# A change to a kernel

A Trainium2 kernel in raw Bass. Each change is traced through the code before it is run; then its result is given, and at the end why.

## The inputs

From the reference program:

~~~python
D_MODEL = 1024
BATCH = 1
SEQ = 256
DEPTH = 2
GRID_W = 64
CTX_LEN = 256
N_MIXERS = 4
EPS = 1e-6
ROPE_THETA = 10000.0
Q_BLOCK = 128
FNET_GROUPS = 8
FNET_GROUP_DIM = D_MODEL // FNET_GROUPS
DIFF_HEAD_DIM = 64
DIFF_HEADS = D_MODEL // (2 * DIFF_HEAD_DIM)
HGRN_EXPAND = 128
HGRN_HEADS = D_MODEL // HGRN_EXPAND
HGRN_HEAD_V = D_MODEL // HGRN_HEADS
HGRN_FORGET_DIM = HGRN_HEADS * HGRN_EXPAND
HGRN_CHUNK = 64
GQA_HEAD_DIM = 128
GQA_Q_HEADS = D_MODEL // GQA_HEAD_DIM
GQA_KV_HEADS = 2
GQA_GROUP = GQA_Q_HEADS // GQA_KV_HEADS
D_FF = -(-8 * D_MODEL // (3 * 256)) * 256
N_FNET_LAYERS = len(range(0, DEPTH, N_MIXERS))
N_DIFF_LAYERS = len(range(1, DEPTH, N_MIXERS))
N_HGRN_LAYERS = len(range(2, DEPTH, N_MIXERS))
N_GQA_LAYERS = len(range(3, DEPTH, N_MIXERS))
DEPTH_2 = 1
D_MIX = D_MODEL
D_LRU = D_MIX // 2
LRU_HEADS = 8
LRU_HEAD_DIM = D_LRU // LRU_HEADS
CONV_WIDTH = 4
LRU_C = 8.0
D_GLA = D_MIX - D_LRU
GLA_HEADS = 4
GLA_DV = D_GLA // GLA_HEADS
TOP_K = 2
def setup_inputs(seed=0):
    out = dict(first_inputs(seed))
    for name, value in second_inputs(seed + 1).items():
        if name != "x":
            out[name + "_2"] = value
    return out
def setup_inputs(seed=0):
    import zlib
    import numpy as np
    out = dict(_drawn_inputs(seed))
    spreads = {}
    factors = {'diff_q_gain': 3.458,
     'diff_k_gain': 4.78,
     'lru_br_2': 18.485,
     'lru_bi_2': 3.961,
     'gla_ba_2': 8.0,
     'b_coarse_2': 8.0,
     'b_fine_2': 8.0,
     'diff_subln_gain': 2.671}
    for name, (base, spread) in spreads.items():
        noise = np.random.default_rng([zlib.crc32(name.encode()), seed]).standard_normal(out[name].shape)
        drawn = base * np.exp(spread * noise) if base else spread * noise
        out[name] = __import__('jax').numpy.asarray(drawn.astype(out[name].dtype))
    for name, factor in factors.items():
        out[name] = (out[name] * factor).astype(out[name].dtype)
    return out
~~~

## The kernel

This version passes the check below. Parts that the changes do not touch are left out, as marked.

~~~python
import math
from contextlib import ExitStack
import numpy as np
import concourse.bass as bass
from concourse import mybir
F32 = mybir.dt.float32
F32R = mybir.dt.float32r
I32 = mybir.dt.int32
U32 = mybir.dt.uint32
ALU = mybir.AluOpType
ACT = mybir.ActivationFunctionType
AX = mybir.AxisListType.X
P = 128
D = 1024
KC = 8
# ... lines 16 to 24 left out
BW = 2048
RING = 4
RING2 = 18
FRONT_BLOCKS, FRONT_SLOT = 24, 18
# ... lines 29 to 34 left out
NCOL = 0
# ... lines 36 to 42 stand in the diff
    KAT[_n] = (NCON, NCON + _k)
    NCON += _k
NE_COLS, NO_COLS = 258, 254
# ... lines 46 to 49 left out
for _n, _k in ROPE:
# ... lines 51 to 56 left out
NSM = 0
for _n, _k in SMALL:
    SAT[_n] = (NSM, NSM + _k)
    NSM += _k
SETS = [(layer, s) for layer in range(3) for s in range(3)]
DIN = (0, 4, 1, 5, 2, 6, 3, 7, 8, 9, 10, 11)
WIN = (0, 1, 4, 5, 6, 7, 2, 3, 8, 9)
SPLIT = [("fnet", b) for b in range(4)]
# ... lines 65 to 68 left out
SPLIT += [("win", b) for b in WIN] + [("wout", b) for b in range(4)]
BLK = {t: m for m, t in enumerate(SPLIT)}
def width(tag):
# ... lines 72 to 89 stand in the diff
    STREAM += [("ada", 2, _s, k) for (_s, k), where in WEIGHED.items() if _t == where[0]]
MOE = []
# ... lines 92 to 96 left out
EARLY = {("win", WIN[5]): 0, ("win", WIN[6]): 1}
STREAM = [x for t in STREAM for x in [t] + ([MOE[EARLY[t]]] if t in EARLY else [])] + MOE[len(EARLY):]
PLACE = {t: n for n, t in enumerate(STREAM)}
NBLK = len(STREAM)
# ... lines 101 to 113 left out
        self.sem, self.value, self.count, self.total = sem, {}, 0, len(events)
# ... lines 115 to 117 left out
    def at(self, *name):
        return self.sem, self.value[name]
    def up(self, *name):
        self.count += 1
        assert self.value[name] == self.count, name
        return self.sem, 1
# ... lines 124 to 127 left out
        self.sem, self.count = sem, 0
    def up(self):
        self.count += 1
        return self.sem, 1
    def now(self):
        return self.sem, self.count
def program(nc, wblk, cols_d, cons_d, small_d, wa2_d, xin_d, xnat_d, dft_d, wny_d, rope_d, out_d):
    ctx = ExitStack()
    with ctx:
# ... lines 137 to 140 left out
        def signal(name, events):
            return Signal(sem(name), events)
# ... lines 143 to 149 left out
        tmp = sb("tmp", [P, 4, L2])
        mod = sb("mod", [P, 3, 96])
        amod = sb("amod", [P, 80])
        pick = sb("pick", [P, 2, 32])
# ... lines 154 to 168 left out
        fold = own("fold", [P, 2, BW])
# ... lines 170 to 200 left out
        att = own("att", [P, 15872])
# ... lines 202 to 224 left out
        bank = [twin[i // 2][:, (i % 2) * 512:(i % 2 + 1) * 512] for i in range(8)]
# ... lines 226 to 233 left out
        cact = part(small, NSM, 2, KC, 32)
        arow = part(small, NSM + 512, 512)
# ... lines 236 to 242 left out
        def col(name, i=0, n=1):
            a = CAT[name][0] + i
            return cols[:, a:a + n]
        def con(name):
            return cons[:, KAT[name][0]:KAT[name][1]]
# ... lines 248 to 255 left out
        ident, ones = con("ident"), con("ones")
# ... lines 257 to 260 left out
        NORM_MOD = ((0, 0), (0, 3), (1, 0), (1, 3), (2, 0), (2, 3), None)
# ... lines 262 to 266 left out
                NORM_A[r, s] = amod[:, o:o + 8]
# ... lines 268 to 275 stand in the diff
        s_dft, s_small, s_wa2, s_out = sem("dft_landed"), sem("small_landed"), sem("wa2_landed"), sem("out_stored")
        s_rope_in = sem("rope_landed")
# ... lines 278 to 280 left out
        FILL = [14, 15, SMALL_SLOT, 7, 8, 9, 10, 11, 12, 13, 6, TMP_SLOT] + [(NPRE + i) % RING for i in range(RING)] + [4, 5]
        slots, landings, uses, earlier = {}, {}, {}, {}
        for n, tag in enumerate(STREAM):
            if tag in MOE:
                slot = FILL[MOE.index(tag) % RING2]
            elif n < FRONT_BLOCKS:
                slot = (0, 1, 2, 3, FRONT_SLOT, FRONT_SLOT + 1, FRONT_SLOT + 2, FRONT_SLOT + 3)[n % 8]
            else:
                slot = sum(t not in MOE for t in STREAM[:n]) % RING
            slots[n], earlier[n], uses[slot] = slot, uses.get(slot, (None, 0))[0], (tag, uses.get(slot, (None, 0))[1] + 1)
            landings[n] = uses[slot][1]
        def landed(tag):
            n = PLACE[tag]
            return s_ring[slots[n]], 16 * landings[n]
        def block_of(tag):
            slot = slots[PLACE[tag]]
            if slot == SMALL_SLOT:
                return small[:, NSM - 1024:NSM + 1024]
            if slot >= FRONT_SLOT:
                return front[:, slot - FRONT_SLOT, :]
# ... lines 301 to 307 stand in the diff
            source = fold[:, m % 2, r] if SPLIT[m][0] == "fnet" else block_of(SPLIT[m])[:, r]
            return source, whi[:, m % 2, r], wlo[:, m % 2, r]
        events = []
        for m, t in enumerate(SPLIT):
# ... lines 312 to 329 left out
            events += mine
        s_wmm = signal("weight_products", events)
        s_cond = signal("conditions_ready", [("c0",), ("c2",)])
# ... lines 333 to 349 stand in the diff
        s_sql = signal("squares_last", [(r,) for r in range(1, 5)])
# ... lines 351 to 357 left out
        s_xroot = signal("token_roots", [(0,)])
# ... lines 359 to 372 stand in the diff
        s_sil = signal("ffn_gates", [(ly, bp, m) for ly in range(2) for bp in range(11) for m in range(2)])
# ... lines 374 to 461 left out
        ada_sums = [tmp.rearrange("p a n -> p (a n)"), stage_sum[0][:, :]]
# ... lines 463 to 470 left out
        EVEN, ODD = slice(0, NE_COLS), slice(NE_COLS, L2)
# ... lines 472 to 474 left out
        evens = fs.rearrange("p t n -> p (t n)")[:, 0:2 * NE_COLS].rearrange("p (j n) -> p j n", j=2)
        def streams(v):
            return v.rearrange("p (s n) -> p s n", s=2)
        def turned_rows(n):
            return bank[{0: 7, 6: 5}.get(n, 6)]
        def unit_turned(u):
            return bank[7 if u == 11 else 4 if u % 2 else 6]
        def fnet_bank(c):
            return bank[(c + 4) % 5]
# ... lines 484 to 535 left out
        causal = con("causal").bitcast(U32)
# ... lines 537 to 540 left out
        iota, slot_row, tri = con("iota"), con("slot"), con("tri")
# ... lines 542 to 569 left out
        def low_parts(e, m):
            e.wait_ge(*s_lov.at(m, 3))
# ... lines 572 to 581 stand in the diff
                slot = slots[n]
                if slot == SMALL_SLOT:
                    e.wait_ge(*s_xp.at("wi", 1))
                    e.wait_ge(*s_adat.at(8))
                elif slot < RING:
                    used(earlier[n])
                elif slot in (14, 15):
                    e.wait_ge(*s_adam.at("rows", slot - 8))
# ... lines 590 to 598 left out
            for n, tag in enumerate(STREAM):
# ... lines 600 to 606 left out
                if tag not in LAST:
                    e.dma_start(block_of(tag)[:, 0:w], wblk[n, :, 0:w]).then_inc(landed(tag)[0], 16)
                elif LAST.index(tag) % 2:
                    for depth in range(2):
                        r = slice(depth * BW // 2, (depth + 1) * BW // 2)
# ... lines 612 to 618 stand in the diff
                    e.dma_start(wa2[:, :], wa2_d).then_inc(s_wa2, 16)
# ... lines 620 to 633 left out
        def pe(e):
            def warm(n, b):
                constants_only(e, n, b)
            def ada_rows(n, ks):
                layer, s = SETS[n]
                for k in ks:
                    tag = ("ada", layer, s, k)
                    w = block_of(tag)
                    e.wait_ge(*landed(tag))
                    if k == 0 and n:
                        e.wait_ge(*s_arow.at(n - 1))
# ... lines 645 to 656 stand in the diff
                t.then_inc(*s_adam.up("sum", n))
            def last_sum(n):
                e.wait_ge(*s_adw.at(n, 7))
                for g in range(4):
                    t = e.matmul(bank[7][32 * g:32 * g + 32, :], pick[:, 0, :], last_sums[n][:, g * 512:(g + 1) * 512],
                                 start=False, stop=True, skip_group_check=True)
                t.then_inc(*s_adam.up("sum", n))
# ... lines 664 to 672 stand in the diff
                e.wait_ge(*s_sqm.at(r))
                e.matmul(bank[SUM_BANK[r]][:, 0:n], ones, NORM_SQ[r][:, 0, 0:n], start=True, stop=False)
                for c in range(MERGED[r][-1] + 1, KC - 1):
# ... lines 676 to 678 left out
                e.matmul(bank[SUM_BANK[r]][:, 0:n], ones, NORM_SQ[r][:, KC - 1, 0:n], start=False, stop=True).then_inc(*s_sum.up(r))
# ... lines 680 to 733 left out
            def fnet_chunk(c):
# ... lines 735 to 739 left out
                for k in range(KC):
# ... lines 741 to 745 left out
                    for n, (x, y) in enumerate(((0, yh), (0, yl), (1, yh))):
                        e.matmul(out[:, r], ws[x][:, k, m * P:(m + 1) * P], y[:, i, r], start=k == 0 and n == 0, stop=k == KC - 1 and n == 2,
                                 skip_group_check=True)
# ... lines 749 to 762 left out
            ada_cols(0)
            spectrum(5, (1,))
# ... lines 765 to 791 stand in the diff
            def first_products(layer, ws, x):
# ... lines 793 to 801 left out
            def ffn(layer, around, after_chunk, after_block):
# ... lines 803 to 808 left out
                first = [parts(("fin", layer, 0), KC), None]
# ... lines 810 to 853 left out
                for half in range(2):
                    for kb in range(6):
# ... lines 856 to 867 left out
                        for kk in range(0 if layer and half and kb == 5 else kn):
# ... lines 869 to 888 left out
                            if k < FC - 1:
# ... lines 890 to 903 stand in the diff
# ... lines 904 to 1375 left out
        def pe_dense(e):
# ... lines 1377 to 1387 left out
            def all_tokens(p, name):
                for kh in range(2):
                    for i in range(2):
# ... lines 1391 to 1393 left out
                        for kk in range(4):
                            for f in range(4):
# ... lines 1396 to 1403 left out
                                t = e.matmul(bank[4 + 2 * i + f // 2][:, (f % 2) * L:(f % 2 + 1) * L], w[:, kk, f * P:(f + 1) * P],
                                             hM[:, 4 * kh + kk, 0:L], start=kh == 0 and kk == 0 and f % 2 == 0, stop=kh == 1 and kk == 3,
                                             skip_group_check=True)
                        t.then_inc(*s_rel.up(*tag))
            def up(p):
                for i in range(2):
                    x = 2 * p + i
                    e.wait_ge(*d_selv.at(x))
                    e.wait_ge(*d_cta.at("comb"))
                    if p:
                        e.wait_ge(*d_hid.at(2 * p - 2, 3))
                    e.matmul(bank[4 + i][:, 0:L], selb[0:NE, :], combT[0:NE, :], start=True, stop=True).then_inc(*d_selp.up(x))
                all_tokens(p, "eg")
                all_tokens(p, "eu")
            def down(p):
                for half in range(2):
                    for i in range(2):
# ... lines 1421 to 1426 left out
                        for q in range(4):
                            for k in range(4):
                                if q == 0 and half == 0:
                                    e.wait_ge(*d_hw.at(x, k))
                                t = e.matmul(acc(4 * half + q), w[:, k, q * P:(q + 1) * P], hide[:, p % 2, i, k, :],
                                             start=p == 0 and i == 0 and q % 2 == 0 and k == 0, stop=p == NP - 1 and i == 1 and k == 3,
                                             skip_group_check=True)
# ... lines 1434 to 1440 left out
        def act(e):
            at = [0]
            def split(upto):
                while at[0] < min(upto, 4 * len(SPLIT)):
# ... lines 1445 to 1452 stand in the diff
                        if m >= 2:
                            e.wait_ge(*s_wmm.at("done", m - 2))
                    e.activation(hi, w, ACT.Copy).then_inc(*s_hi.up(m, h))
# ... lines 1456 to 1462 stand in the diff
                ready(c)
                e.activation(NORM_SQ[r][:, c, 0:n], xT[:, c, 0:n], ACT.Square).then_inc(*s_sqa.up(r, c))
            def squares(r, ready, cs):
# ... lines 1466 to 1473 left out
            def high(r, between={}):
                layer, chunk6 = NORM_MOD[r]
                dst = NORM_DST[r] if r == 5 else NORM_DST[r][0]
                for c in range(KC):
                    split(between.get(c, 0))
                    for s, (a, b) in enumerate(NORM_STREAMS[r]):
                        if c == 0:
                            e.wait_ge(*modulated(layer, s, chunk6))
                        e.wait_ge(*s_ny.at(r, c, s))
                        e.activation(dst[:, c, a:b], NORM_SQ[r][:, c, a:b], ACT.Identity, bias=modcol(layer, s, chunk6, c)).then_inc(*s_nh.up(r, c, s))
# ... lines 1484 to 1499 left out
            e.activation(cact[:, 0, :, 0:2], col("cond0", 0, 16).rearrange("p (k s) -> p k s", s=2), ACT.Silu).then_inc(*s_cond.up("c0"))
            e.activation(cact[:, 1, :, 0:1], col("cond2", 0, 8).rearrange("p (k s) -> p k s", s=1), ACT.Silu).then_inc(*s_cond.up("c2"))
# ... lines 1502 to 1504 left out
            def scale_spectrum(c):
                e.wait_ge(*s_d1.at(c))
                for s in range(2):
# ... lines 1508 to 1514 stand in the diff
                e.activation(yh[:, i, :], spectrum_bank[i][:, :], ACT.Copy).then_inc(*s_d2h.up(i))
# ... lines 1516 to 1534 stand in the diff
                def high_pair(half, k):
                    e.wait_ge(*s_hid.at(layer, k))
                    before = k - nsp if k >= nsp else FC - 1 - (FC - 1 - k) % nsp
                    if k >= nsp:
                        e.wait_ge(*s_wmm.at("fout", layer, half, before))
                    elif half and before < FC - 1:
                        e.wait_ge(*s_wmm.at("fout", layer, 0, before))
# ... lines 1542 to 1544 left out
                if layer:
                    squares(3, ready, (6,))
                e.preload_act_table_set(LN_EXP)
# ... lines 1548 to 1556 stand in the diff
                        if layer:
# ... lines 1558 to 1576 left out
                for half in range(2):
                    pairs_done = 0 if half else nsp
                    for kb in range(6):
                        kn = 4 if kb < 5 else 2
                        m = BLK["fout", layer, half, kb]
                        for kk in range(kn):
                            while pairs_done < min(FC, 4 * kb + kk + nsp):
                                high_pair(half, pairs_done)
                                pairs_done += 1
# ... lines 1586 to 1592 stand in the diff
                    a = 2 * (j - 8)
# ... lines 1594 to 1600 stand in the diff
            split(4 * (BLK["din", DIN[1]] + 1))
            root(2)
            high(2)
# ... lines 1604 to 1889 left out
        def pool(e):
            e.memset(cact[:, :, :, :], 0.0).then_inc(*s_zero.up("cact"))
            e.memset(wny, 0.0).then_inc(*s_zero.up("wny"))
            e.memset(eps, EPS).then_inc(*s_zero.up("eps"))
            e.memset(pick[:, 0, 0:1], 1.0)
            e.memset(pick[:, 0, 1:32], 0.0)
# ... lines 1896 to 1908 stand in the diff
            e.wait_ge(*s_tab.at("scaled"))
            for i, name in enumerate(("qgain", "kgain")):
# ... lines 1911 to 1951 left out
        def dve(e):
            at = [0]
            def split(upto):
                while at[0] < min(upto, 4 * len(SPLIT)):
                    m, h = divmod(at[0], 4)
                    at[0] += 1
# ... lines 1958 to 1985 stand in the diff
                tag, n = ("ada", 2, s, k), 6 + s
                w, c, total = block_of(tag), cact[:, 1, k, 0:1], last_sums[6 + s]
                e.wait_ge(*landed(tag))
# ... lines 1989 to 1998 left out
            def square(r, c, ready):
                n = NORM_N[r]
                ready(c)
                t = e.tensor_tensor(NORM_SQ[r][:, c, 0:n], xT[:, c, 0:n], xT[:, c, 0:n], ALU.mult)
                t.then_inc(*(s_sqv.up(r, c) if c < KC - 1 else s_sql.up(r)))
            def merge(r, cs):
                n, sq = NORM_N[r], NORM_SQ[r]
                for c in cs:
                    e.wait_ge(*(s_sqa if c in ACT_SQUARES[r] else s_sqv).at(r, c))
                    if c == 1:
                        e.wait_ge(*s_sqa.at(r, 0))
                    else:
                        e.wait_ge(*own_v.now())
                    e.tensor_tensor(sq[:, 0, 0:n], sq[:, 0, 0:n], sq[:, c, 0:n], ALU.add).then_inc(*(s_sqm.up(r) if c == MERGED[r][-1] else own_v.up()))
# ... lines 2013 to 2015 left out
            def gains(r):
                layer, chunk6 = NORM_MOD[r]
# ... lines 2018 to 2026 left out
            def normed(r, after_six=lambda: None, between={}):
# ... lines 2028 to 2031 left out
                def low(c):
                    layer, chunk6 = NORM_MOD[r]
# ... lines 2034 to 2057 left out
            e.tensor_tensor(wnl[:, :], wny, wnh[:, :].bitcast(F32), ALU.subtract).then_inc(*s_fnv.up("weights"))
            mods(0)
# ... lines 2060 to 2069 stand in the diff
                e.wait_ge(*s_fnv.at("joined", c))
                for s in range(2):
                    r = slice(s * L, (s + 1) * L)
                    e.scalar_tensor_tensor(xT[:, c, r], tmp[:, c % 4, r], modcol(0, s, 2, c), xT[:, c, r], ALU.mult, ALU.add).then_inc(*s_fnx.up(c, s))
            def scale_spectrum(c):
                e.wait_ge(*s_d1.at(c))
                for s in range(2):
# ... lines 2077 to 2083 stand in the diff
                shift = mod[:, 0, :].rearrange("p (s x) -> p s x", s=2)[:, :, c:c + 1]
                e.scalar_tensor_tensor(Z[:, c, :, 127:128], shift, math.sqrt(2.0), Z[:, c, :, 127:128], ALU.mult, ALU.add).then_inc(*s_dc.up(c))
# ... lines 2086 to 2097 stand in the diff
                e.wait_ge(*s_d2h.at(i))
                e.tensor_tensor(yl[:, i, :], spectrum_bank[i][:, :], yh[:, i, :].bitcast(F32), ALU.subtract).then_inc(*s_fnv.up("low", i))
# ... lines 2100 to 2126 stand in the diff
                ns = n // L
                nsp = NSP[layer]
                hid, hsp, sil = FHID[layer], FHSP[layer], FSIL[layer]
                def low_pair(half, k):
                    e.wait_ge(*s_hph.at(layer, half, k))
                    e.tensor_tensor(hsp[:, k % nsp, 1, 0:n], hid[:, k, 0:n], hsp[:, k % nsp, 0, 0:n].bitcast(F32),
                                    ALU.subtract).then_inc(*s_hpl.up(layer, half, k))
                if layer == 0:
                    gains(1)
                second = 4 * BLK["fin", layer, 1]
                if layer:
# ... lines 2138 to 2144 stand in the diff
                        split(4 * (BLK["fin", layer, 2 * bp + what] + 2))
# ... lines 2146 to 2163 left out
                for half in range(2):
                    pairs_done = 2 if half else nsp
                    for kb in range(6):
# ... lines 2167 to 2175 left out
                        if kb == 5:
                            for q in range(4):
# ... lines 2178 to 2181 left out
                                for s in range(ns):
                                    r = slice(s * L, (s + 1) * L)
                                    e.scalar_tensor_tensor(xT[:, c, r], bank[c % 6][:, r], modcol(layer, s, 5, c), xT[:, c, r],
                                                           ALU.mult, ALU.add).then_inc(*s_fx.up(layer, c, s))
                                after_add(c)
            def ada_fin(p, m):
# ... lines 2188 to 2200 stand in the diff
                if j == 10 and kk in (1, 2):
                    merge(2, (1, 2) if kk == 1 else (3,))
                if (j, kk) == (10, 3):
                    gains(2)
            def added0(c):
                if c == 7:
                    square(2, 7, lambda c: e.wait_ge(*s_fx.at(0, c, 1)))
            e.wait_ge(*s_zero.at("cact"))
            ffn(0, None, ada_fin, ada_fout, added0)
            second = 4 * BLK["din", DIN[1]]
# ... lines 2211 to 2217 left out
            e.tensor_reduce(lcol[:, 0:2], tiny[:, 0:128].rearrange("p (a b) -> p a b", a=2), AX, ALU.add).then_inc(*s_lam.up("sum"))
# ... lines 2219 to 2702 left out
def constants():
    f = np.zeros((P, NCON), np.float32)
    def put(name, a):
        f[:, KAT[name][0]:KAT[name][1]] = np.asarray(a, np.float64).reshape(P, -1)
# ... lines 2707 to 2718 left out
    put("slot", np.tile(np.arange(64) + 1, (P, 1)))
    put("tri", np.triu(np.ones((P, P)), 1))
    put("iota", np.tile(np.arange(8) - 99.0, (P, 1)))
    sel = np.zeros((P, 8))
# ... lines 2723 to 2728 stand in the diff
    row = np.repeat(np.arange(L // 64, dtype=np.float32), 64)
# ... lines 2730 to 2733 left out
def kernel(**inputs):
# ... lines 2735 to 2749 left out
    def folded(b):
        rows = np.zeros((2, KC, 64, 256), np.float32)
        rows[0] = groups8[:, 0:64, b * 256:(b + 1) * 256]
        rows[1, :, 1:] = groups8[:, :64:-1, b * 256:(b + 1) * 256]
        return rows.reshape(2, 4, P, 256).transpose(2, 0, 1, 3).reshape(P, -1)
    wblk = np.zeros((NBLK, P, BW), np.float32)
# ... lines 2756 to 2762 stand in the diff
            b = t[2] // 2 + (t[2] % 2) * (DFF // 256)
            wblk[n] = colblock(w["ffn_w_in"][t[1]], b)
# ... lines 2765 to 2777 left out
    def put(name, a):
        cols[:, CAT[name][0]:CAT[name][1]] = np.ascontiguousarray(a).reshape(-1, P).T
# ... lines 2780 to 2829 left out
~~~

## The check

Each version is built for the chip and then run in the instruction-level simulator with its race detector on. The run must end, and the outputs must be finite and agree with the reference within bounds. A version can fail by a data race, a semaphore race, a deadlock, NaN or inf, wrong values, a read of memory that it has not written, or a refusal by the build. The simulator fills memory that was never written with NaN and refuses most reads of bytes that still belong to an earlier tile.

## Change 1, to the kernel above

~~~diff
--- before.py
+++ after.py
@@ -36,7 +36,7 @@
 for _n, _k in COLS:
     CAT[_n] = (NCOL, NCOL + _k)
     NCOL += _k
-CONS = [("ident", 128), ("ones", 128), ("causal", 128), ("iota", 8), ("slot", 64), ("tri", 128), ("sel", 8)]
+CONS = [("ident", 128), ("ones", 128), ("causal", 128), ("iota", 8), ("slot", 64), ("tri", 128), ("sel", 8), ("sel2", 8)]
 KAT = {}
 NCON = 0
 for _n, _k in CONS:
@@ -72,18 +72,25 @@
     return BW // 2 if tag[0] == "fout" and tag[3] == 5 else BW
 WEIGHED = {(0, 2 + i): (("fin", 0, 3 * i + 3), 3 * i + 2) for i in range(6)}
 WEIGHED.update({(1, 1 + i): (("fin", 0, 2 * i + 19), 2 * i + 18) for i in range(2)})
-WEIGHED.update({(1, 3 + i): (("fout", 0, j // 6, j % 6), (j, kk)) for i, (j, kk) in enumerate(((3, 1), (4, 1), (6, 1), (7, 1), (8, 1)))})
+WEIGHED.update({(1, 3 + i): (("fout", 0, j // 6, j % 6), (j, kk)) for i, (j, kk) in enumerate(((7, 0), (7, 2), (8, 0), (8, 2), (9, 1)))})
 WEIGHED.update({(2, 1 + i): (("fin", 1, 2 * i + 4), 2 * i + 4) for i in range(7)})
-PE_ROWS = {n: range(8) if n < 3 else range(2) if n == 6 else range(1) for n in (0, 1, 2, 6, 7, 8)}
-STREAM = [("ada", 0, 0, k) for k in range(8)]
-FRONT = {0: [(1, k) for k in range(5)], 1: [(1, k) for k in range(5, 8)], 3: [(2, k) for k in range(8)]}
+PE_ROWS = {0: range(8), 1: range(4), 2: range(8), 6: range(2), 7: range(1), 8: range(1)}
+ADA0 = {0: (0, 2), 1: (2, 1), 2: (3, 2), "g2": (5, 1)}
+ORDER = [0, 1, 2, "g2", 3, 4, 5, 6, 7, 8]
+BEFORE = dict(zip(ORDER[1:], ORDER[:-1]))
+G2 = 4
+def weighed_set(p):
+    return ("g2", p) if p < G2 else (3 + (p - G2) // 8, (p - G2) % 8)
+STREAM = [("ada", 0, 0, k) for k in range(8)] + [("fnet", 0), ("ada", 0, 1, 0), ("ada", 0, 1, 1), ("fnet", 1), ("ada", 0, 1, 2), ("ada", 0, 1, 3),
+                                                 ("fnet", 2), ("fnet", 3)] + [("ada", 0, 2, k) for k in range(8)]
 _first = BLK["fin", 0, 0]
 for _m, _t in enumerate(SPLIT):
+    if _t[0] == "fnet":
+        continue
     STREAM.append(_t)
-    if 1 <= _m - _first <= 24:
-        STREAM.append(("ada", 1) + divmod(_m - _first - 1, 8))
-    if _t[0] == "fnet":
-        STREAM += [("ada", 0, s, k) for s, k in FRONT.get(_t[1], ())]
+    if 1 <= _m - _first <= 24 + G2:
+        _n, _k = weighed_set(_m - _first - 1)
+        STREAM.append(("ada", 0, 3, _k) if _n == "g2" else ("ada", 1, _n - 3, _k))
     for _after, _s, _ks in ((("din", DIN[1]), 0, range(2)), (("fin", 1, 1), 1, range(1)), (("win", WIN[0]), 2, range(1))):
         if _t == _after:
             STREAM += [("ada", 2, _s, k) for k in _ks]
@@ -268,8 +275,8 @@
         NORM_A[6, 0] = col("gfin", 0, 8)
         NORM_DST = (None, FH[0], AH, FH[1], XH, hM, hM)
         SUM_BANK = (None, 5, 3, 5, 3, 5, 4)
-        ACT_SQUARES = (None, (0, 2, 4, 6), (0, 2, 4, 5, 6), (0, 2, 4, 6), (0, 2, 4, 5, 6))
-        MERGED = (None, range(7), range(4), range(6), range(6))
+        ACT_SQUARES = (None, range(7), (0, 2, 4, 5, 6), (0, 2, 4, 6), (0, 2, 4, 5, 6))
+        MERGED = (None, range(6), range(4), range(6), range(6))
         s_ring = [sem(f"ring{i}_landed") for i in range(RING2 + 4)]
         s_upper = [sem(f"last{i}_upper_landed") for i in range(4)]
         s_cols, s_cons, s_x = sem("cols_landed"), sem("cons_landed"), sem("x_landed")
@@ -301,7 +308,7 @@
             return ring[:, slot, :] if slot < RING else flat(tmp) if slot == TMP_SLOT else ring2[:, slot - RING, :]
         s_hi = signal("weights_high", [(m, h) for m in range(len(SPLIT)) for h in range(4)])
         s_lov = signal("weights_low", [(m, h) for m in range(len(SPLIT)) for h in range(4)])
-        s_fold = signal("weights_folded", [(b, odd) for b in range(4) for odd in range(2)])
+        s_fold = signal("weights_folded", [(b, h) for b in range(4) for h in range(4)])
         def quarter(m, h):
             n = width(SPLIT[m]) // 4
             r = slice(h * n, (h + 1) * n)
@@ -333,17 +340,19 @@
         s_zero = signal("cleared", [("cact",), ("wny",), ("eps",), ("pick",), ("lx",), ("sT",)])
         events = []
         for n, (layer, s) in enumerate(SETS):
+            if n == 3:
+                events.append([("sum", "g2"), ("rows", "g2")])
             mine = [[(n, k)] for k in PE_ROWS.get(n, ())] + [[("sum", n)]] * (layer > 0)
             mine[-1].append(("rows", n))
             events += mine
         s_adam = signal("ada_products", events)
-        s_adv = signal("ada_weighted", [(n, k) for n in (3, 4, 5) for k in range(8)])
+        s_adv = signal("ada_weighted", [weighed_set(p) for p in range(24 + G2)])
         s_adw = signal("ada_last_weighted", [(6 + s, k) for s, k in WEIGHED])
-        s_arow = signal("ada_rows", [(n,) for n in range(9)])
-        s_adat = signal("ada_columns", [(n,) for n in range(9)])
-        s_mod = signal("modulation", [(n, s) for n in range(9) for s in range(1 if n >= 6 else 2)])
+        s_arow = signal("ada_rows", [(n,) for n in ORDER])
+        s_adat = signal("ada_columns", [(n,) for n in ORDER])
+        s_mod = signal("modulation", [(n, s) for n in ORDER for s in range(1 if n in (6, 7, 8) else 2)])
         def modulated(layer, s, chunk6):
-            return s_mod.at(3 * layer + chunk6 // 2, s)
+            return s_mod.at(3 * layer + chunk6 // 2 if layer else (0, 0, 1, 2, 2, "g2")[chunk6], s)
         s_sqa = signal("squares_act", [(r, c) for r in range(1, 5) for c in ACT_SQUARES[r]] + [(6, c) for c in range(KC)])
         s_sqv = signal("squares_dve", [(r, c) for r in range(1, 5) for c in range(KC - 1) if c not in ACT_SQUARES[r]] + [(5, KC - 1)])
         s_sqm = signal("squares_merged", [(r,) for r in range(1, 6)])
@@ -359,14 +368,15 @@
         s_fs = signal("token_waves_scaled", [(t,) for t in range(4)])
         s_a0 = signal("fnet_scales", [(0,)])
         s_d1 = signal("dft_tokens", [(c,) for c in range(KC)])
-        s_za = signal("spectrum_scaled_act", [(c,) for c in range(0, KC, 2)])
-        s_zv = signal("spectrum_scaled_dve", [(c,) for c in range(1, KC, 2)])
+        ACT_SCALED, DVE_SCALED = (0, 2, 4, 6, 7), (1, 3, 5)
+        s_za = signal("spectrum_scaled_act", [(c,) for c in ACT_SCALED])
+        s_zv = signal("spectrum_scaled_dve", [(c,) for c in DVE_SCALED])
         s_dc = signal("spectrum_shifted", [(c,) for c in range(KC)])
         spectra = [(i,) for i in range(4)] + [("ny",)]
         s_d2 = signal("dft_channels", spectra)
         s_d2h = signal("dft_high", [("weights",)] + spectra)
         s_fnv = signal("fnet_dve", [("weights",)] + [("low",) + x for x in spectra] + [("joined", c) for c in range(KC)])
-        s_fna = signal("fnet_even_kept", [(c,) for c in range(KC)])
+        s_fna = signal("fnet_even_kept", [(c, x) for c in range(KC) for x in ("rows", "ends")])
         s_fnx = signal("fnet_added", [(c, s) for c in range(KC) for s in range(2)])
         s_half = signal("chunk_low_halves_kept", [(p, m) for p in range(22) for m in range(2)])
         s_whole = signal("chunk_halves_summed", [(p, m) for p in range(22) for m in range(2)])
@@ -572,10 +582,13 @@
         def sync(e):
             def used(tag):
                 if tag[0] == "fnet":
-                    e.wait_ge(*s_fold.at(tag[1], 1))
+                    e.wait_ge(*s_fold.at(tag[1], 3))
                 elif tag[0] == "ada":
                     signal = s_adv if tag[1] == 1 else s_adw if tag[1] == 2 and tag[2:] in WEIGHED else s_adam
-                    e.wait_ge(*signal.at(3 * tag[1] + tag[2], tag[3]))
+                    if tag[1:3] == (0, 3):
+                        e.wait_ge(*s_adv.at("g2", tag[3]))
+                    else:
+                        e.wait_ge(*signal.at(3 * tag[1] + tag[2], tag[3]))
                 else:
                     low_parts(e, BLK[tag])
             def room(n):
@@ -612,7 +625,7 @@
                         for i in (LAST.index(tag) - 1, LAST.index(tag)):
                             x = LAST[i]
                             e.dma_start(block_of(x)[:, r], wblk[PLACE[x], :, r]).then_inc(landed(x)[0] if depth else s_upper[i], 16)
-                if n == 18:
+                if n == 14:
                     e.dma_start(xT[:, :, :], xin_d).then_inc(s_x, 16)
                 if n == 30:
                     e.dma_start(small[:, 0:NSM], small_d).then_inc(s_small, 16)
@@ -645,12 +658,15 @@
                         if n == 1:
                             e.wait_ge(*s_mod.at(0, 1))
                     for g in range(4):
-                        t = e.matmul(bank[7][32 * g:32 * g + 32, :], cact[:, 1 if layer == 2 else 0, k, :], w[:, g * 512:(g + 1) * 512],
-                                     start=k == 0, stop=k == 7, skip_group_check=layer == 2)
+                        depth = 2 * k + g // 2 if n == 1 else k
+                        t = e.matmul(bank[7][32 * g:32 * g + 32, :], cact[:, 1 if layer == 2 else 0, depth, :], w[:, g * 512:(g + 1) * 512],
+                                     start=k == 0, stop=k == (3 if n == 1 else 7), skip_group_check=layer == 2)
                     t.then_inc(*s_adam.up(n, k))
             def ada_sum(n):
-                e.wait_ge(*s_adv.at(n, 7))
-                e.wait_ge(*s_arow.at(n - 1))
+                e.wait_ge(*s_adv.at(n, 3 if n == "g2" else 7))
+                if n == "g2":
+                    e.wait_ge(*s_zero.at("pick"))
+                e.wait_ge(*s_arow.at(BEFORE[n]))
                 for s in range(2):
                     for g in range(4):
                         t = e.matmul(bank[7][32 * g:32 * g + 32, :], pick[:, s, :], ada_sums[s][:, g * 512:(g + 1) * 512], start=s == 0, stop=s == 1)
@@ -664,9 +680,9 @@
             def ada_cols(n):
                 e.wait_ge(*s_arow.at(n))
                 if n:
-                    e.wait_ge(*s_mod.at(n - 1, 0 if n > 6 else 1))
+                    e.wait_ge(*s_mod.at(BEFORE[n], 0 if n in (7, 8) else 1))
                 for j in range(4):
-                    t = e.matmul(turned_rows(n)[:, 8 * j:8 * j + 8], arow[:, j * P:(j + 1) * P], con("sel"), start=True, stop=True)
+                    t = e.matmul(turned_rows(n)[:, 8 * j:8 * j + 8], arow[:, j * P:(j + 1) * P], con("sel2" if n in (1, "g2") else "sel"), start=True, stop=True)
                 t.then_inc(*s_adat.up(n))
             def sums(r):
                 n = NORM_N[r]
@@ -765,27 +781,24 @@
             spectrum(6)
             spectrum(7)
             channels(0)
-            ada_rows(1, range(1))
             channels(1)
             nyquist(0)
-            ada_rows(1, range(1, 2))
             channels(2)
-            ada_rows(1, range(2, 3))
+            ada_rows(1, range(1))
             channels(3)
             nyquist(1)
-            MODS = {0: (1, range(3, 5)), 1: (1, range(5, 7)), 2: (1, range(7, 8)), 4: (2, range(1)), 5: (2, range(1, 2)), 6: (2, range(2, 4))}
+            ada_rows(1, range(1, 2))
+            MODS = {0: (1, range(2, 4)), 3: (2, range(1)), 4: (2, range(1, 3)), 5: (2, range(3, 5)), 6: (2, range(5, 6))}
             for c in range(KC):
                 fnet_chunk(c)
                 if c in MODS:
                     ada_rows(*MODS[c])
-                if c == 3:
+                if c == 1:
                     ada_cols(1)
-            for k in range(4, 7):
-                ada_rows(2, range(k, k + 1))
-                warm(1, 5)
+            ada_rows(2, range(6, 8))
             sums(1)
-            ada_rows(2, range(7, 8))
             ada_cols(2)
+            warm(3, 7)
             def mm2(b, w, k, start, stop):
                 e.matmul(b[:, :].rearrange("p (x n) -> p x n", x=2), w[0], FHB[1][:, :, k, :], start=start, stop=stop, skip_group_check=True)
                 return e.matmul(b[:, 0:L], w[1], FH[1][0][:, k, :], start=False, stop=stop, skip_group_check=True)
@@ -890,14 +903,16 @@
                                 t.then_inc(*s_wmm.up("fout", layer, half, k))
                         after_block(6 * half + kb)
             def ada_chunk(p, m):
-                if m == 0 and p in (8, 16):
-                    ada_sum(2 + p // 8)
-                if m == 0 and p in (10, 18):
-                    ada_cols(2 + p // 8)
+                if m == 0 and p in (4, 12, 20):
+                    ada_sum({4: "g2", 12: 3, 20: 4}[p])
+                if m == 0 and p in (6, 14):
+                    ada_cols({6: "g2", 14: 3}[p])
             def ada_block(j):
-                if j == 2:
+                if j == 0:
+                    ada_cols(4)
+                if j == 7:
                     ada_sum(5)
-                if j == 4:
+                if j == 8:
                     ada_cols(5)
             ffn(0, lambda: None, ada_chunk, ada_block)
             def unit(u):
@@ -1445,8 +1460,8 @@
                     m, h = divmod(at[0], 4)
                     at[0] += 1
                     w, hi, _ = quarter(m, h)
-                    if SPLIT[m][0] == "fnet" and h % 2 == 0:
-                        e.wait_ge(*s_fold.at(SPLIT[m][1], h // 2))
+                    if SPLIT[m][0] == "fnet":
+                        e.wait_ge(*s_fold.at(SPLIT[m][1], h))
                     if h == 0:
                         if SPLIT[m][0] != "fnet":
                             e.wait_ge(*landed(SPLIT[m]))
@@ -1456,7 +1471,7 @@
             def arow_of(i):
                 e.wait_ge(*s_adam.at("rows", i))
                 if i:
-                    e.wait_ge(*s_adat.at(i - 1))
+                    e.wait_ge(*s_adat.at(BEFORE[i]))
                 e.activation(arow[:, :], bank[7][:, :], ACT.Copy).then_inc(*s_arow.up(i))
             def square(r, c, ready):
                 n = NORM_N[r]
@@ -1508,7 +1523,7 @@
                     t = e.activation(Z[:, c, s, :], bank[FIRST[c]][:, s * L:(s + 1) * L], ACT.Copy, scale=NORM_A[0, s][:, c:c + 1])
                 t.then_inc(*s_za.up(c))
             e.wait_ge(*s_a0.at(0))
-            for c in range(0, KC, 2):
+            for c in ACT_SCALED:
                 scale_spectrum(c)
             for i in range(4):
                 e.wait_ge(*s_d2.at(i))
@@ -1516,19 +1531,25 @@
                 split(i + 1)
             e.wait_ge(*s_d2.at("ny"))
             e.activation(nyh[:, :], nyquist_bank[:, EVEN], ACT.Copy).then_inc(*s_d2h.up("ny"))
+            split(8)
             for c in range(KC):
                 e.wait_ge(*s_wmm.at("fnet", c // 2, c % 2))
                 if c >= 2:
                     e.wait_ge(*s_fnv.at("joined", c - 2))
-                e.activation(evens[:, c % 2, :], fnet_bank(c)[:, EVEN], ACT.Identity, bias=col("fb", c)).then_inc(*s_fna.up(c))
-                if c == 2:
+                even = fnet_bank(c)[:, EVEN]
+                e.activation(evens[:, c % 2, :], even, ACT.Identity, bias=col("fb", c)).then_inc(*s_fna.up(c, "rows"))
+                if c >= 4:
+                    e.wait_ge(*s_fnx.at(c - 4, 1))
+                e.activation(streams(tmp[:, c % 4, :])[:, :, 0:129:128], streams(even)[:, :, 0:129:128], ACT.Identity, bias=col("fb", c)).then_inc(*s_fna.up(c, "ends"))
+                if c == 0:
                     arow_of(1)
                 if c in (1, 3, 5):
-                    split(2 * c + 6)
-                if c >= 5:
-                    square(1, 2 * (c - 5), lambda a: e.wait_ge(*s_fnx.at(a, 1)))
+                    split({1: 12, 3: 16, 5: 16}[c])
+                if c >= 2:
+                    square(1, c - 2, lambda a: e.wait_ge(*s_fnx.at(a, 1)))
             square(1, 6, lambda a: e.wait_ge(*s_fnx.at(a, 1)))
-            def ffn(layer, ready, after_root, after_fin, after_block):
+            split(20)
+            def ffn(layer, ready, before_root, after_fin, after_block):
                 n = FN[layer]
                 nsp = NSP[layer]
                 hid, hsp, sil = FHID[layer], FHSP[layer], FSIL[layer]
@@ -1548,9 +1569,9 @@
                 second = 4 * BLK["fin", layer, 1]
                 if layer:
                     split(second + 2)
+                before_root()
                 root(2 * layer + 1)
-                after_root()
-                high(2 * layer + 1, {} if layer else {0: second, 2: second + 2, 5: second + 4})
+                high(2 * layer + 1, {} if layer else {2: second + 2, 5: second + 4})
                 for bp in range(11):
                     for what in range(2):
                         split(4 * (BLK["fin", layer, 2 * bp + what] + 2))
@@ -1586,7 +1607,7 @@
                             split(4 * (m + 1) + (kk + 1) * (4 // kn))
                         after_block(6 * half + kb)
             def early2(j):
-                if j == 2:
+                if j == 7:
                     arow_of(5)
                     e.dma_start(rope, rope_d).then_inc(s_rope_in, 16)
                 if j in (8, 9):
@@ -1594,7 +1615,7 @@
                     e.wait_ge(*s_hpl.at(0, 1, a))
                     square(2, a, lambda c: e.wait_ge(*s_fx.at(0, c, 1)))
             ffn(0, None, lambda: arow_of(2),
-                lambda p: arow_of(2 + p // 8) if p in (8, 16) else None, early2)
+                lambda p: arow_of({4: "g2", 12: 3, 20: 4}[p]) if p in (4, 12, 20) else None, early2)
             split(4 * (BLK["din", DIN[0]] + 1))
             e.wait_ge(*s_hpl.at(0, 1, 7))
             squares(2, lambda c: e.wait_ge(*s_fx.at(0, c, 1)), (4, 5, 6))
@@ -1896,13 +1917,6 @@
             e.memset(pick[:, 1, 0:1], 0.0)
             e.memset(pick[:, 1, 1:2], 1.0)
             e.memset(pick[:, 1, 2:32], 0.0).then_inc(*s_zero.up("pick"))
-            for b in range(4):
-                w = block_of(("fnet", b))
-                e.wait_ge(*landed(("fnet", b)))
-                if b >= 2:
-                    e.wait_ge(*s_lov.at(b - 2, 3))
-                e.tensor_tensor(fold[:, b % 2, 0:1024], w[:, 0:1024], w[:, 1024:2048], ALU.add).then_inc(*s_fold.up(b, 0))
-                e.tensor_tensor(fold[:, b % 2, 1024:2048], w[:, 0:1024], w[:, 1024:2048], ALU.subtract).then_inc(*s_fold.up(b, 1))
             e.wait_ge(*s_adam.at("sum", 5))
             e.wait_ge(s_rope_in, 16)
             e.tensor_scalar(rop("qgain"), rop("qgain"), 0.125, None, ALU.mult).then_inc(*s_tab.up("scaled"))
@@ -1958,28 +1972,39 @@
                     w, hi, lo = quarter(m, h)
                     e.wait_ge(*s_hi.at(m, h))
                     e.tensor_tensor(lo, w, hi.bitcast(F32), ALU.subtract).then_inc(*s_lov.up(m, h))
+            def fold_block(b):
+                w = block_of(("fnet", b))
+                e.wait_ge(*landed(("fnet", b)))
+                for h in range(4):
+                    r = slice(h % 2 * 512, h % 2 * 512 + 512)
+                    mirrored = slice(r.start + 1024, r.stop + 1024)
+                    e.tensor_tensor(fold[:, b % 2, h * 512:(h + 1) * 512], w[:, r], w[:, mirrored], ALU.subtract if h >= 2 else ALU.add).then_inc(*s_fold.up(b, h))
             def mods(n):
-                layer, half = SETS[n]
+                layer = 0 if n in ADA0 else n // 3
+                first, count = ADA0[n] if n in ADA0 else (2 * (n % 3), 2)
                 e.wait_ge(*s_adat.at(n))
                 pv = turned_rows(n)[:, 0:32].rearrange("p (j g s) -> p s g j", j=4, g=4)
                 for s in range(1 if layer == 2 else 2):
-                    o = s * 48 + half * 16
-                    e.tensor_tensor(mod[:, layer, o:o + 16].rearrange("p (g j) -> p g j", g=4), pv[:, s, :, :],
-                                    col(f"ada{layer}", half * 16, 16).rearrange("p (g j) -> p g j", g=4), ALU.add).then_inc(*s_mod.up(n, s))
+                    o = s * 48 + first * 8
+                    e.tensor_tensor(mod[:, layer, o:o + 8 * count].rearrange("p (g j) -> p g j", j=4), pv[:, s, 0:2 * count, :],
+                                    col(f"ada{layer}", first * 8, 8 * count).rearrange("p (g j) -> p g j", j=4), ALU.add).then_inc(*s_mod.up(n, s))
             def weigh(p, s):
-                n, k = 3 + p // 8, p % 8
-                tag = ("ada", 1, p // 8, k)
-                w, c = block_of(tag), cact[:, 0, k, s:s + 1]
+                n, k = weighed_set(p)
+                tag = ("ada", 0, 3, k) if n == "g2" else ("ada", 1, n - 3, k)
+                w = block_of(tag)
                 if s == 0:
                     e.wait_ge(*landed(tag))
                     if k:
                         e.wait_ge(*s_adv.at(n, k - 1))
-                    elif n > 3:
-                        e.wait_ge(*s_adam.at("sum", n - 1))
-                if k == 0:
-                    t = e.tensor_scalar(ada_sums[s], w, c, None, ALU.mult)
-                else:
-                    t = e.scalar_tensor_tensor(ada_sums[s], w, c, ada_sums[s], ALU.mult, ALU.add)
+                    elif n != "g2":
+                        e.wait_ge(*s_adam.at("sum", BEFORE[n]))
+                for a, depth in ((0, 2 * k), (BW // 2, 2 * k + 1)) if n == "g2" else ((0, k),):
+                    r = slice(a, a + BW // 2 if n == "g2" else BW)
+                    c = cact[:, 0, depth, s:s + 1]
+                    if k == 0:
+                        t = e.tensor_scalar(ada_sums[s][:, r], w[:, r], c, None, ALU.mult)
+                    else:
+                        t = e.scalar_tensor_tensor(ada_sums[s][:, r], w[:, r], c, ada_sums[s][:, r], ALU.mult, ALU.add)
                 if s:
                     t.then_inc(*s_adv.up(n, k))
             def weigh_last(s, k):
@@ -2060,10 +2085,9 @@
             gains(0)
             def join(c):
                 out, even, odd = streams(tmp[:, c % 4, :]), streams(evens[:, c % 2, :]), streams(fnet_bank(c)[:, ODD])
-                e.wait_ge(*s_fna.at(c))
+                e.wait_ge(*s_fna.at(c, "ends"))
                 if c >= 4:
                     e.wait_ge(*s_fnx.at(c - 4, 1))
-                e.tensor_copy(out[:, :, 0:129:128], even[:, :, 0:129:128])
                 e.tensor_tensor(out[:, :, 1:128], even[:, :, 1:128], odd, ALU.subtract)
                 e.tensor_tensor(out[:, :, 129:256], even[:, :, 1:128][:, :, ::-1], odd[:, :, ::-1], ALU.add).then_inc(*s_fnv.up("joined", c))
             def add_fnet(c):
@@ -2077,7 +2101,7 @@
                     t = e.tensor_scalar(Z[:, c, s, :], bank[FIRST[c]][:, s * L:(s + 1) * L], NORM_A[0, s][:, c:c + 1], None, ALU.mult)
                 t.then_inc(*s_zv.up(c))
             def shift_spectrum(c):
-                if c % 2:
+                if c in DVE_SCALED:
                     e.wait_ge(*s_zv.at(c))
                 else:
                     e.wait_ge(*s_za.at(c))
@@ -2086,12 +2110,12 @@
             e.wait_ge(*s_a0.at(0))
             scale_spectrum(1)
             shift_spectrum(0)
+            shift_spectrum(1)
             scale_spectrum(3)
-            shift_spectrum(1)
             shift_spectrum(2)
+            shift_spectrum(3)
+            fold_block(0)
             scale_spectrum(5)
-            shift_spectrum(3)
-            scale_spectrum(7)
             for c in range(4, KC):
                 shift_spectrum(c)
             for i in range(4):
@@ -2100,27 +2124,28 @@
                 split(i + 1)
             e.wait_ge(*s_d2h.at("ny"))
             e.tensor_tensor(nyl[:, :], nyquist_bank[:, EVEN], nyh[:, :].bitcast(F32), ALU.subtract).then_inc(*s_fnv.up("low", "ny"))
+            fold_block(1)
+            split(8)
             join(0)
+            fold_block(2)
             join(1)
-            split(8)
-            join(2)
-            join(3)
-            split(10)
             mods(1)
             e.wait_ge(*s_mod.at(1, 1))
             e.wait_ge(s_x, 16)
             add_fnet(0)
+            add_fnet(1)
             split(12)
-            for c in range(1, KC):
-                if c >= 4:
-                    join(c)
+            for c in range(2, KC):
+                join(c)
                 add_fnet(c)
-                if c % 2:
-                    square(1, c, lambda c: e.wait_ge(*s_fnx.at(c, 1)))
-                if c == 5:
+                if c >= 3:
+                    merge(1, (c - 2,))
+                if c == 2:
+                    fold_block(3)
+                if c == 3:
                     split(16)
-                if c >= 6:
-                    merge(1, (1, 2) if c == 6 else (3, 4, 5, 6))
+            square(1, 7, lambda c: e.wait_ge(*s_fnx.at(c, 1)))
+            split(20)
             mods(2)
             def ffn(layer, ready, after_fin, after_k, after_add):
                 n = FN[layer]
@@ -2138,7 +2163,6 @@
                     split(second + 2)
                     normed(3, lambda: split(second + 2))
                 else:
-                    split(second)
                     normed(1, between={2: second + 1, 4: second + 2, 6: second + 3})
                 for bp in range(11):
                     for what in range(2):
@@ -2188,13 +2212,15 @@
                 weigh(p, m)
                 if m:
                     weigh_at(p, (0, 1))
-                if m and p in (10, 18):
-                    mods(2 + p // 8)
+                if m and p in (6, 14):
+                    mods({6: "g2", 14: 3}[p])
             def ada_fout(j, kk):
-                if j < 2 and kk % 2:
-                    weigh(22 + j, kk // 2)
+                if j in (0, 1, 2, 3, 4, 6) and kk % 2:
+                    weigh(22 + min(j, 5), kk // 2)
                 weigh_at((j, kk), (1,))
-                if (j, kk) == (5, 0):
+                if (j, kk) == (1, 0):
+                    mods(4)
+                if (j, kk) == (9, 0):
                     mods(5)
                 if j in (8, 9) and kk == 3:
                     square(2, 2 * j - 15, lambda c: e.wait_ge(*s_fx.at(0, c, 1)))
@@ -2723,6 +2749,10 @@
     for g in range(4):
         sel[32 * g, 2 * g] = sel[32 * g + 1, 2 * g + 1] = 1.0
     put("sel", sel)
+    sel2 = np.zeros((P, 8))
+    for g in range(4):
+        sel2[32 * g, 2 * (g % 2)] = sel2[32 * g + 1, 2 * (g % 2) + 1] = 1.0
+    put("sel2", sel2)
     return f, dft
 def rotation():
     inv = (np.float32(10000.0) ** (-np.arange(16, dtype=np.float32) / np.float32(16))).astype(np.float32)
@@ -2756,7 +2786,12 @@
     for n, t in enumerate(STREAM):
         if t[0] == "ada":
             m = w["w_ada_2"][0] if t[1] == 2 else w["w_ada"][t[1]]
-            wblk[n] = m[t[3] * P:(t[3] + 1) * P, t[2] * BW:(t[2] + 1) * BW]
+            if t[1] == 0 and t[2] in (1, 3):
+                a = 2048 if t[2] == 1 else 5120
+                wblk[n] = m[t[3] * 2 * P:(t[3] + 1) * 2 * P, a:a + BW // 2].reshape(2, P, BW // 2).transpose(1, 0, 2).reshape(P, BW)
+            else:
+                a = 3072 if t[1:3] == (0, 2) else t[2] * BW
+                wblk[n] = m[t[3] * P:(t[3] + 1) * P, a:a + BW]
         elif t[0] == "fnet":
             wblk[n] = folded(t[1])
         elif t[0] == "fin":
~~~

### Trace

1. The diff, hunk by hunk.
- Constants: `sel2`, 8 columns more in `cons` (32 bytes a partition).
- Schedule tables: `WEIGHED` for set 7 moves to (7,0)…(9,1); layer 0 becomes sets 0, 1, 2 and "g2"; `STREAM` is reordered; `ORDER`/`BEFORE` replace n-1.
- Norm 1: `ACT_SQUARES` is range(7), `MERGED` is range(6).
- Signals: `s_fold` by quarters; `s_adam`, `s_adv`, `s_arow`, `s_adat`, `s_mod` gain "g2"; `s_za`/`s_zv` split 5/3; `s_fna` has rows and ends.
- sync: `used`, and `xT` loaded at n == 14.
- PE: `ada_rows`, `ada_sum`, `ada_cols`, `MODS`, `warm(3, 7)`, new points p and j.
- ACT: fold waits, ends written to `tmp`, squares, splits, `arow_of`.
- Pool: fold removed. DVE: fold added, `mods`, `weigh`, join order, merges.
- Host: `sel2`, blocks of ada sets.

2. Is the layer 0 algebra right? For n = 1, `depth = 2 * k + g // 2`: k=0 gives depths 0,0,1,1, k=3 gives 6,6,7,7, inside KC=8. The host packs rows 256k..256k+255 as two halves of 1024 columns, so half 0 is depth 2k. Groups g and g+2 hold partial sums of the same columns. `sel2[32 * g, 2 * (g % 2)]` adds them into output columns 0..3 of each j, and columns 4..7 are zero. `mods(1)` reads `pv[:, s, 0:2 * count]` with count 1, so g=0,1, eight columns at first=2. Columns 2048..3071 are chunk 2. Set 2 takes 3072..5119, chunks 3 and 4; g2 takes 5120.., chunk 5. `modulated` maps (0,0,1,2,2,"g2"). This closes.

3. Does the front ring fit? The stream is 8 ada0, then fnet0 (n=8), ada1 0,1 (9,10), fnet1 (11), ada1 2,3 (12,13), fnet2 (14), fnet3 (15), ada2 0..7 (16..23). That is 24, equal to `FRONT_BLOCKS`. fin 0 is n=24 in slot 0, whose previous tenant is n=16, ada2_0, read by PE after chunk 3. n=16 waits for `s_fold.at(0, 3)`, n=19 for fnet1, n=22 and 23 for fnet2 and fnet3. No load needs a later load's consumer. The front slots now end with ada2 4..7 instead of 0..3. What else lies on `front` is in lines left out; PE reads all four before `sums(1)`, so writers after the root follow them.

4. Is `fold`, now written by DVE, ordered? ACT waits `s_fold.at(b, h)` per quarter, and h=0..3 writes columns h*512, add for h<2 and subtract after, as `quarter` reads. DVE's low part reads after `s_hi`, itself after `s_fold`, so its read-after-write has a semaphore. `fold_block(2)` rewrites half 0 without `s_lov.at(0, 3)`: does an earlier read remain open? It stands after `join(0)`, which waits on `s_fna.at(0, "ends")`, after ACT's wait for `s_wmm.at("fnet", 0, 0)`, PE's product with the low parts of block 0. PE's wait for them is in lines left out. ACT's reads are closed by `s_hi`. `fold_block(3)` follows `join(2)`, chunk 2, which uses block 1: the same chain.

5. Can ACT, DVE and PE wait in a ring during fnet?
- ACT: per i, high then `split(i+1)` needing fold 0, made by DVE before `scale_spectrum(5)`. `split(8)` needs fold 1, made after nyl, which needs `s_d2h` "ny", issued by ACT before.
- c=0: ACT writes rows and ends, then `arow_of(1)` waits for set 1 k=3, which PE issues after chunk 0. PE after chunk 1 runs `ada_cols(1)`. DVE `mods(1)` follows join(1), then adds 0 and 1.
- c=1: ACT `split(12)` needs fold 2 (before join(1)) and block 0's products done.
- c=2: ACT's square 0 waits for add 0, free of join(2). DVE makes fold 3.
- c=3: ACT `split(16)` needs fold 3 and block 1 done; DVE's merge 1 needs square 1, issued after that split.
- c=7: ACT squares 5; DVE merges 5, `MERGED[r][-1]`, raising `s_sqm`. Square 6 and DVE's square 7 follow.
No cycle.

6. The new ACT access to `tmp`: `streams(even)[:, :, 0:129:128]` has 129 columns a stream, so 0 and 128; the output takes 0 and 128 of 256. Shapes are [128,2,2] on both sides, fp32, PSUM to SBUF. For c≥4 it waits `s_fnx.at(c - 4, 1)`, after the last reader of that tmp row. DVE waits for "ends" before touching the bank; the Trainium skill's PSUM page makes two engines in one bank an error, and this wait separates the pair. Ends completing implies rows completed, as ScalarE is strict FIFO. `add_fnet` is behind join, which waited for ends.

7. Spectrum scaling: ACT issues 0,2,4,6,7; DVE 1,3,5; `shift_spectrum(7)` takes `s_za`. Signal orders match issue. Whether PE lines left out name chunk 7 in `s_zv` cannot be seen.

8. End of the mixer. PE runs rows(2,6..7), `sums(1)`, `ada_cols(2)`, `warm(3, 7)`. ACT does square 6, `split(20)` (fin 0 landed, block 2 done), `arow_of(2)` before the root. DVE does square 7, `split(20)`, `mods(2)`. PE's sum needs square 7, issued before DVE's wait. `warm` writes bank 7 after `ada_cols(2)` waited on `s_arow.at(2)`, so ACT's read of bank 7 is done. In `sums(1)`, chunk 6 now stands alone; its wait is in lines left out, which already served a separate ACT chunk 6 for norm 3.

9. Weighed sets. Positions p=0..3 are g2, 4..11 set 3, 12..19 set 4, 20..27 set 5. `ada_sum` at p=4, 12, 20 meets the end of each. DVE's weigh(4) waits `("sum","g2")`, weigh(12) sum 3, weigh(20) sum 4. For p≥22, j=0..4 gives 22..26 and j=6 gives 27; j=5 has only two kk and is skipped. Halves of g2 are disjoint slices; k≥1 waits on the previous `s_adv`. `pick` is covered by the added wait. `s_adam` places g2 between 2 and 3, as issued. Each `ada_cols` waits the previous set's `s_mod` before rewriting bank 6: g2 on 2, 3 on g2, 4 on 3, 5 on 4.

10. fout ring: a27, fout7, k3, k4, fout8, k5, k6, fout9, k7, fout10. fout8 replaces a27, weighed by (6,3), and is first split at (7,0). fout9 replaces k4, weighed at (7,2), needed at (8,0). fout10 replaces k5, weighed at (8,0), needed at (9,0). fout11 replaces k6, weighed at (8,2), needed at (10,0). No stall ring. `ada_sum(5)` after block 7 needs a27 at (6,3); ACT `arow_of(5)` stands at j=7, and `mods(5)` at (9,0) follows `ada_cols(5)` after block 8. `mods(4)` at (1,0) follows cols after block 0. g2 is ready at p=6, long before chunk 5 scales fout.

11. Weighing: every new producer has a wait chain, and counts agree with issue order. The riskiest access is `fold_block(2)` overwriting half 0, closed by `join(0)` waiting on `s_fna.at(0, "ends")`. What remains is aliasing of `front`, and lines left out that might name a renamed event. The forecast is a pass.

Verdict before the run: it passes the check (chance of passing: 77 in 100).

### Result

The version passed the check. It also gave the right result on a Trainium2 chip.

## Why change 1 passed

A near version failed with a data race:

~~~text
RaceCondition: Single-core race (core 0)
READ(stream_sum) without proper synchronization with prior op WRITE(att) that updates rope_landed to 16, but this READ only waited on rope_landed >= 0. The prior op is SDMA packets on HWDGE queue of Activation (qActDynamicHW) engines 0,1,2,3,4,5,6,7,8,9,10,11,12,13,14,15 (#7 on engine 0).
Prior Instruction I-1239 : ACT DMACopy out=[dt.float32@att_set+14848:[[15872, 128], [1, 1024]]] in=[dt.float32@in_rope_set:[[1024, 128], [1, 1024]]] queue=qActDynamicHW mode=Copy oob_is_err=True cce_op=AluOpType.bypass single_packet=False ant_dge_precooked=True  update:S[rope_landed]+=16
[cut]
~~~

From that version to this one:

~~~diff
--- before.py
+++ after.py
@@ -1610,5 +1610,4 @@
                 if j == 7:
                     arow_of(5)
-                if j == 2:
                     e.dma_start(rope, rope_d).then_inc(s_rope_in, 16)
                 if j in (8, 9):
~~~

The change moves the end of set 5's weighing from fout (1,3) to (6,3), and `ada_sum(5)` from after block 2 to after block 7. The running sums live in `ada_sums = [tmp…, stage_sum[0][:, :]]`. The message ties a write of `att` from column 14848 on, for 1024 columns, to a read of `stream_sum`, so these share bytes. `stream_sum` is likely `stage_sum[0]`; its declaration is left out.

This version also moves the rope load. In `early2`, `if j == 7:` runs `arow_of(5)` and then `e.dma_start(rope, rope_d)`. `arow_of` first waits `s_adam.at("rows", 5)`, raised by `ada_sum(5)`, the last reader of the sums, so the load cannot start earlier. Before the change both also stood together, at `j == 2`.

The near version kept the load under `if j == 2:`, away from `arow_of(5)`. The `s` = 1 weighing of position 24, at j = 2, and those of positions 25, 26 and 27, at j = 3, 4 and 6, were then still to come, each reading `ada_sums[s]`, followed by PE's sum. The printed code of `weigh` and `ada_sum` has no wait on `rope_landed`, and the message says of the read it caught that it "only waited on rope_landed >= 0". The reader's instruction is cut: likely a weighing read on DVE or the PE sum. The rule is the message's: a read must be ordered with the DMA that writes its bytes.

The trace in hindsight. The forecast was right. Steps 5, 9 and 10 did most to decide it: the fnet wait chain, the `s_adv` order and the fout ring all recount. The gap is in step 10, which places `arow_of(5)` at j=7 but omits the rope load that moves with it and that writes bytes shared with `stream_sum`, likely one of the two sums. Step 11 names `fold_block(2)` as the riskiest access instead; its closing by `join(0)` holds. Steps 3, 4, 7 and 8 rested partly on left-out lines (users of `front`, PE's wait for the low parts, PE's waits on chunk 7, the body of `sums`), and the pass settles those doubts for the simulator; the chip run gave the right result.

To carry over. When a change delays the last read of an accumulator, list every DMA that is to replace the accumulator in memory that may share its bytes, and check that each is issued after a wait for that new last read.
